# A change to a kernel

A Trainium2 kernel in Tile. Each change is traced through the code before it is run; then its result is given, and at the end why.

## The inputs

From the reference program:

~~~python
D_MODEL = 1024
BATCH = 1
SEQ = 512
DEPTH = 2
GRID_W = 64
CTX_LEN = 256
N_Q_HEADS = 8
N_KV_HEADS = 2
GQA_GROUP = N_Q_HEADS // N_KV_HEADS
HEAD_DIM = 128
ATTN_WIDTH = N_Q_HEADS * HEAD_DIM
KV_WIDTH = N_KV_HEADS * HEAD_DIM
ROPE_THETA = 10000.0
ROPE_FREQS = HEAD_DIM // 4
Q_BLOCK = 128
ATTN_SCALE = 1.0 / math.sqrt(HEAD_DIM)
GMLP_WIDTH = D_MODEL
GMLP_GROUPS = 4
GMLP_GROUP_DIM = GMLP_WIDTH // GMLP_GROUPS
CHUNK = 128
CONV_WIDTH = D_MODEL
CONV_KERNEL = 31
CONV_PAD = CONV_KERNEL // 2
N_BRANCHES = 3
D_FF = 4 * D_MODEL
EPS = 1e-6
Q_OFF = 0
K_OFF = Q_OFF + ATTN_WIDTH
V_OFF = K_OFF + KV_WIDTH
GU_OFF = V_OFF + KV_WIDTH
GV_OFF = GU_OFF + GMLP_WIDTH
CG_OFF = GV_OFF + GMLP_WIDTH
GATE_OFF = CG_OFF + 2 * CONV_WIDTH
IN_COLS = GATE_OFF + N_BRANCHES * D_MODEL
DEPTH_2 = 1
HEAD_DIM_2 = 64
GDN_HEADS = 6
GDN_CONV = 4
GDN_CHUNK = 64
GDN_WIDTH = GDN_HEADS * HEAD_DIM_2
NSA_HEADS = 6
NSA_KV_HEADS = 2
NSA_GROUP = NSA_HEADS // NSA_KV_HEADS
CMP_LEN = 32
WINDOW = 512
def setup_inputs(seed=0):
    out = dict(first_inputs(seed))
    for name, value in second_inputs(seed + 1).items():
        if name != "x":
            out[name + "_2"] = value
    return out
def setup_inputs(seed=0):
    import zlib
    import numpy as np
    out = dict(_drawn_inputs(seed))
    spreads = {}
    factors = {'ctx': 4.208,
     'q_norm_g': 8.0,
     'k_norm_g': 8.0,
     'conv_b': 7.147,
     'conv_norm_b': 8.0,
     'norm_mix_2': 5.479,
     'gdn_norm_2': 8.0,
     'nsa_q_norm_2': 8.0,
     'nsa_k_norm_2': 8.0,
     'cmp_pos_2': 6.276,
     'norm_ffn_2': 4.411}
    for name, (base, spread) in spreads.items():
        noise = np.random.default_rng([zlib.crc32(name.encode()), seed]).standard_normal(out[name].shape)
        drawn = base * np.exp(spread * noise) if base else spread * noise
        out[name] = __import__('jax').numpy.asarray(drawn.astype(out[name].dtype))
    for name, factor in factors.items():
        out[name] = (out[name] * factor).astype(out[name].dtype)
    return out
~~~

## The kernel

This version passes the check below. Parts that the changes do not touch are left out, as marked.

~~~python
import math
from contextlib import ExitStack
import numpy as np
import concourse.bass as bass
import concourse.tile as tile
from concourse import mybir
F32 = mybir.dt.float32
F32R = mybir.dt.float32r
AF = mybir.ActivationFunctionType
ALU = mybir.AluOpType
AX = mybir.AxisListType.X
PSUM = bass.MemoryType.PSUM
DRAM = bass.MemoryType.DRAM
P = 128
D = 1024
KT = 8
S = 512
NCTX = 256
EPS = 1e-6
CW = 256
Q0, K0, V0, GU0, GV0, CG0, CG1, GA0, GG0, GC0 = (
    0, 1024, 1280, 1536, 2560, 3584, 4608, 5632, 6656, 7680)
PC_MIXPRE, PC_MIXPOST, PC_FFPRE, PC_FFPOST, PC_CB, PC_CNG, PC_CNB, PC_GN = range(0, 64, 8)
# ... lines 24 to 29 left out
class FM:
    def __init__(self, b, n, T, dt, name, new=None):
        self.b, self.n, self.T, self.dt, self.name = b, n, T, dt, name
        self.new = new or b.t
        self.per = S // T
        self.tiles = {}
    def k(self, i):
        t = i // self.per
        if t not in self.tiles:
            self.tiles[t] = self.new(f"{self.name}{t}", self.dt)
        o = (i % self.per) * self.T
        return self.tiles[t][:, o:o + self.T]
class Cols:
    def __init__(self, fm, c0, c1):
        self.fm, self.c0, self.c1, self.T = fm, c0, c1, c1 - c0
    def k(self, i):
        return self.fm.k(i)[:, self.c0:self.c1]
class Tiles:
    def __init__(self, tiles):
        self.tiles, self.T = tiles, S
    def k(self, i):
        return self.tiles[i]
HALVES = ((0, 256), (256, 512))
NB = {"n": 5, "e": 2, "wr": 4, "wh": 4, "wl": 4, "gl": 3, "sm": 32, "t": 51}
class Parts:
    def __init__(self, b, n, T, dt, name, new=None):
        self.T = T
        self.parts = [FM(b, n, 256, dt, f"{name}{i}", new) for i in range(T // 256)]
    def cut(self, c0, c1):
        return [(self.parts[a // 256], a, a + 256) for a in range(c0, c1, 256)]
class Stream:
    def __init__(self, name, T, ctx):
        self.name, self.T, self.nt, self.ctx = name, T, T // P, ctx
        self.halves = HALVES if T == S else ((0, T),)
def advance(g, n=1):
    for _ in range(n):
# ... lines 66 to 68 left out
def interleave(a, b, na, nb):
    la = lb = True
    while la or lb:
        la = la and advance(a, na)
        lb = lb and advance(b, nb)
class Builder:
    def __init__(self, es, tc, I):
# ... lines 76 to 81 stand in the diff
        self.sp = ent(tc.tile_pool(name="sp", bufs=4))
        self.tp = ent(tc.tile_pool(name="tp", bufs=NB["t"]))
        self.dp = ent(tc.tile_pool(name="dp", bufs=1, space=DRAM))
        self.bg = []
        self.bg_rate = 0.0
        self.bg_acc = 0.0
        self.in_bg = False
    def nm(self, name):
        self.uid += 1
        return f"{name}_{self.uid}"
    def fy(self, name, dt=F32):
        return self.xp.tile([P, S], dt, tag="fy", bufs=self.nfy, name=self.nm(name))
    def t(self, name, dt=F32):
        return self.tp.tile([P, S], dt, tag="t", name=self.nm(name))
    def n(self, name, T=S, dt=F32):
        return self.sp.tile([P, S], dt, tag="n", bufs=NB["n"], name=self.nm(name))[:, 0:T]
    def e(self, name, T=S, dt=F32):
        return self.sp.tile([P, S], dt, tag="e", bufs=NB["e"], name=self.nm(name))[:, 0:T]
    def psum(self, name="g"):
        return self.ps.tile([P, 512], F32, tag="g", bufs=4, name=self.nm(name))
    def psum2(self, name="s"):
        if self.ps_y:
            return self.ps.tile([P, 512], F32, tag="y", bufs=4, name=self.nm(name))
        return self.ps.tile([P, 1024], F32, tag="s2", bufs=2, name=self.nm(name))
    def small(self, n, name="sm"):
        return self.sp.tile([P, 24], F32, tag="sm", bufs=NB["sm"], name=self.nm(name))[:, 0:n]
    def tick(self, w=1.0):
        if self.in_bg:
            return
        self.bg_acc += self.bg_rate * w
        while self.bg and self.bg_acc >= 1.0:
            self.bg_acc -= 1.0
            self.run_bg()
    def run_bg(self):
        self.in_bg = True
        self.bg.pop(0)()
        self.in_bg = False
    def flush_bg(self):
        while self.bg:
            self.run_bg()
        self.bg_acc = 0.0
    def keeping(self, load, passes=2, num=KT):
        kept = {}
        def run(number):
            n = NB["wh"] if number < passes - 1 else 0
            ks = list(range(num))[::-1] if number % 2 else list(range(num))
            for i, k in enumerate(ks):
                W = kept.pop(k, None)
                if W is None:
                    W = load(k)
                if i >= num - n:
                    kept[k] = W
# ... lines 134 to 141 stand in the diff
        lo = self.wp.tile([P, KT * P], F32R, tag="wl", bufs=NB["wl"], name=self.nm("wl"))[:, 0:n]
        nc.scalar.copy(hi, raw)
# ... lines 144 to 149 stand in the diff
        raw = self.wp.tile([P, KT * P], F32, tag="wr", bufs=NB["wr"], name=self.nm("wr"))
        nc.sync.dma_start(raw, ap)
        for u in range(2):
            hi, lo = self.t("wth", F32R), self.t("wtl", F32R)
            self.split(raw[:, u * S:(u + 1) * S], hi, lo)
            r += [[w[:, k * P:(k + 1) * P] for w in (hi, lo)] for k in range(4)]
        return r
    def mm3(self, ps, a, b, start, stop):
        mm = self.nc.tensor.matmul
        mm(ps, a[0], b[0], start=start, stop=False)
        mm(ps, a[0], b[1], start=False, stop=False)
        mm(ps, a[1], b[0], start=False, stop=stop)
    def gemm(self, ps, W, act, n=P, ks=range(KT), first=0, last=KT - 1):
# ... lines 163 to 172 stand in the diff
        for k in range(KT):
            self.mm3(ps, [x.k(k)[:, j * P:(j + 1) * P] for x in act], W[k], k == 0, k == KT - 1)
    def split(self, src, hi, lo):
        self.nc.scalar.copy(hi, src)
        self.nc.vector.tensor_sub(lo, src, hi.bitcast(F32))
    def colsum(self, acc, T, ps=None):
        ps = self.psum2("cs") if ps is None else ps
        for j in range(T // P):
            self.nc.tensor.matmul(ps[:, j:j + 1], acc[:, j * P:(j + 1) * P], self.ones, start=True, stop=True)
        return ps[:, :T // P]
    def rsqrt(self, ss, n, scale, post=None, rows=P):
        nc = self.nc
        v = self.small(n)[0:rows]
        nc.vector.tensor_scalar(v, ss, scale, EPS, op0=ALU.mult, op1=ALU.add)
        r = self.small(n)[0:rows]
        nc.gpsimd.tensor_tensor(r, v, self.mhalf[0:rows].to_broadcast([rows, n]), ALU.pow)
        if post is not None:
            r2 = self.small(n)[0:rows]
            nc.vector.tensor_scalar(r2, r, post, None, op0=ALU.mult)
            return r2
        return r
    def bcast(self, col, T, ps=None):
        ps = self.psum2("bc") if ps is None else ps
        for j in range(T // P):
            self.nc.tensor.transpose(ps[:, j * P:(j + 1) * P],
                                     col[:, j:j + 1].to_broadcast([P, P]), self.ident)
        return ps[:, :T]
    def add_sq(self, acc, src, k, tile, eng=None):
        nc = self.nc
        if k == 0:
            nc.scalar.activation(acc, src, AF.Square)
        else:
            sq = tile("sq", acc.shape[1])
            nc.scalar.activation(sq, src, AF.Square)
            (eng or nc.gpsimd).tensor_tensor(acc, acc, sq, ALU.add)
    def row_scale(self, acc, T):
        return self.rsqrt(self.colsum(acc, T), T // P, 1.0 / D)
    def norm_apply(self, x, T, bc, A, B, hi, lo, ks=range(KT)):
        nc = self.nc
        for k in ks:
            u = self.n("u", T)
            nc.vector.tensor_mul(u, x.k(k), bc)
            f = self.n("f", T)
            if B is None:
                nc.scalar.activation(hi.k(k), u, AF.Copy, scale=A[:, k:k + 1])
                nc.gpsimd.tensor_scalar(f, u, A[:, k:k + 1], 1.0, op0=ALU.mult, op1=ALU.mult)
            else:
                nc.scalar.activation(hi.k(k), u, AF.Identity, scale=A[:, k:k + 1], bias=B[:, k:k + 1])
                nc.gpsimd.tensor_scalar(f, u, A[:, k:k + 1], B[:, k:k + 1], op0=ALU.mult, op1=ALU.add)
            nc.vector.tensor_tensor(lo.k(k), f, hi.k(k).bitcast(F32), ALU.subtract)
    def new_act(self, T, name, n=KT):
        return [FM(self, n, T, F32R, name + "h"), FM(self, n, T, F32R, name + "l")]
    def load_x(self, dram, T, name):
        x = FM(self, KT, T, F32, name)
        per = S // T
        for k in range(0, KT, per):
# ... lines 229 to 234 stand in the diff
        for k in range(0, KT, 2):
            x.k(k)
            self.nc.sync.dma_start(x.tiles[k // 2].rearrange("p (k t) -> p k t", t=256),
                                   src[:, k:k + 2, i * 256:i * 256 + 256])
    def store_half(self, x, dram, i):
        T = dram.shape[1] // KT
        dst = dram.rearrange("p (k t) -> p k t", t=T)
        for k, t in x.tiles.items():
            self.nc.sync.dma_start(dst[:, 2 * k:2 * k + 2, i * 256:i * 256 + 256],
                                   t.rearrange("p (k t) -> p k t", t=256))
    def store_x(self, x, dram):
        for i, t in x.tiles.items():
            self.nc.sync.dma_start(dram[:, i * S:(i + 1) * S], t)
    def setup(self):
        nc, I = self.nc, self.I
# ... lines 250 to 258 left out
    def setup_layers(self, pool):
        nc, I = self.nc, self.I
# ... lines 261 to 263 left out
        sc = pool.tile([P, 2 * KT], F32, name="scc")
        nc.scalar.activation(sc, self.cc, AF.Silu)
        self.st = pool.tile([P, KT, 32], F32, name="adast")
# ... lines 267 to 269 left out
        for l in range(2):
# ... lines 271 to 273 left out
            self.mod.append(pool.tile([P, 12, 2, 4], F32, name=f"mod{l}"))
    def setup_rope(self):
        nc, I, pool = self.nc, self.I, self.lp
# ... lines 277 to 281 left out
        nc, I, pool = self.nc, self.I, self.xp
# ... lines 283 to 289 left out
    def ada_jobs(self, l, c0, c1):
        nc = self.nc
        jobs = []
# ... lines 293 to 296 left out
            raw = self.wp.tile([P, KT * P], F32, tag="wr", bufs=NB["wr"], name=self.nm("wr"))
# ... lines 298 to 307 left out
        def end(c):
# ... lines 309 to 318 left out
            del v[c]
        for c in range(c0, c1):
            for g in range(4):
                jobs.append(lambda c=c, g=g: chunk(c, g))
                if g == 1 and c > c0:
                    jobs.append(lambda c=c: end(c - 1))
            jobs.append(lambda c=c: row(c))
        return jobs + [lambda: None, lambda: end(c1 - 1)]
    def vec(self, l, i, s):
        return self.mod[l][:, 2 * i:2 * i + 2, s, :]
    def fold(self, l, s, i, pc, plus_one, name):
        nc = self.nc
        r = self.lp.tile([P, KT], F32, tag=f"fold{s}_{i}", bufs=2, name=self.nm(name))
        g = self.pcol[l][:, pc:pc + KT].rearrange("p (a b) -> p a b", b=4)
        nc.vector.scalar_tensor_tensor(r.rearrange("p (a b) -> p a b", b=4), self.vec(l, i, s),
                                       1.0 if plus_one else 0.0, g, op0=ALU.add, op1=ALU.mult)
        return r
    def shift(self, l, s, i, name):
        r = self.lp.tile([P, KT], F32, tag=f"shift{s}_{i}", bufs=2, name=self.nm(name))
# ... lines 338 to 346 stand in the diff
        nc.scalar.activation(a, ps, AF.Copy, scale=g)
        r = self.n("rr", T)
        nc.scalar.activation(r[0:64], ps[64:128], AF.Copy, scale=g[64:128])
        nc.scalar.activation(r[64:128], ps[0:64], AF.Copy, scale=g[0:64])
        nc.vector.tensor_mul(a, a, self.cos[:, t0:t0 + T])
# ... lines 352 to 390 stand in the diff
        W = len(kvs) * 256
        nk = W // P
        vt = [[v.k(j) for v in V] for (K, V) in kvs for j in range(2)]
        qs, work = {}, {}
        def project(hd, part):
            if part == 0:
                qs[hd] = [self.psum("q")[:, :T], self.win(l, Q0 + hd * P)]
                self.gemm(*qs[hd], h, ks=range(0, 4))
                return
            ps, w = qs[hd]
            self.gemm(ps, w, h, ks=range(4, 8))
            sq = self.n("hsq", T)
            nc.scalar.activation(sq, ps, AF.Square)
            if st.ctx:
                a = self.n("qa", T)
                nc.scalar.activation(a, ps, AF.Copy, scale=g)
            else:
                a = self.rope(ps, T, 0, g)
            q = [self.t("qh", F32R)[:, :T], self.t("ql", F32R)[:, :T]]
            self.split(a, *q)
            qs[hd] = [q, sq]
        def stats(hd):
            q, sq = qs[hd]
            ss = self.colsum(sq, T, self.psum("cs"))
            qs[hd] = [q, self.rsqrt(ss, st.nt, 1.0 / P, post=1.0 / math.sqrt(P))]
# ... lines 416 to 448 left out
        def values(hd, qp):
            PT = work.pop((hd, qp))
            kv = hd // 4
# ... lines 452 to 461 left out
        for t in range(first, n + lv):
# ... lines 463 to 465 left out
            if nqp == 2:
                if 0 <= hd < 8:
                    project(hd, part)
                if part == 0 and 0 <= hd - 1 < 8:
                    stats(hd - 1)
            else:
                if 0 <= hd < 8:
                    project(hd, 0)
                    project(hd, 1)
                if 0 <= hd - 1 < 8:
                    stats(hd - 1)
            if 0 <= t - lv < n:
                values(*units[t - lv])
            if 0 <= t - lt < n:
# ... lines 480 to 485 stand in the diff
        for k in range(n):
            self.split(x.k(k), r[0].k(k), r[1].k(k))
        return r
    def branch(self, st, l, h, act, wname, gate0, merged, ahead, out=None):
        nc, T = self.nc, st.T
        sg = FM(self, KT, T, F32, "sg")
        def gate(k):
            pg = self.psum("pg")[:, :T]
            self.gemm(pg, self.win(l, gate0 + k * P), h)
            nc.scalar.activation(sg.k(k), pg, AF.Sigmoid)
            self.tick()
        for k in range(ahead):
            gate(k)
# ... lines 499 to 505 stand in the diff
                nc.vector.tensor_mul(sg.k(k), pb, sg.k(k))
                nc.gpsimd.tensor_tensor(merged.k(k), merged.k(k), sg.k(k), ALU.add)
            if out:
                self.split(merged.k(k), out[0].k(k), out[1].k(k))
            self.tick()
            if k + ahead < KT:
                gate(k + ahead)
    def gmlp(self, st, l, h):
        nc, T = self.nc, st.T
        gv = [[self.t("gv") for _ in range(2)] for _ in range(st.nt)]
        ss = [self.small(4) for _ in range(st.nt)]
        for c in range(4):
            W = self.win_tok(l, GV0 + c * CW)
            for j in range(st.nt):
                ps = self.psum("gv")[:, :CW]
                self.gemm_tok(ps, W, h, j)
                o = (c % 2) * CW
                dst = gv[j][c // 2][:, o:o + CW]
                nc.scalar.activation(dst, ps, AF.Gelu_apprx_tanh)
                junk = self.e("junk", CW)
                nc.scalar.activation(junk, dst, AF.Square, accum_out=ss[j][:, c:c + 1])
                self.tick(0.5)
        for j in range(st.nt):
            s1 = self.small(1)
            nc.vector.tensor_reduce(s1, ss[j], AX, ALU.add)
            rs = self.rsqrt(s1, 1, 1.0 / D)
# ... lines 532 to 534 left out
        pend = None
# ... lines 536 to 549 left out
        for k in range(KT):
# ... lines 551 to 556 left out
            pend = (k, u)
        finish(*pend)
        return act
    def conv_jobs(self, st, l, h, Y):
        nc, T = self.nc, st.T
        pc = self.pcol[l]
        jobs = []
# ... lines 564 to 594 left out
    def conv_act_jobs(self, st, l, Y, act):
        nc, T = self.nc, st.T
# ... lines 597 to 606 left out
            nc.vector.tensor_scalar(mu, self.colsum(v["ss"], T), 1.0 / D, None, op0=ALU.mult)
            v["mu"] = mu
        def square():
            bc = self.bcast(v["mu"], T)
# ... lines 611 to 615 left out
        def scale():
            v["rs"] = self.row_scale(v["acc"], T)
        def bcast():
            v["bc"] = self.bcast(v["rs"], T)
        def apply(k):
            nc.vector.tensor_mul(Y.k(k), Y.k(k), v["bc"])
# ... lines 622 to 630 left out
    def acc(self, T, name="acc"):
        return self.sp.tile([P, 256], F32, tag="acc", bufs=4, name=self.nm(name))[:, 0:T]
    def norm_jobs(self, x, T, rs, A, B, hv):
        v = {}
        def step(k):
            if k == 0:
                v["bc"] = self.bcast(rs() if callable(rs) else rs, T)
            self.norm_apply(x, T, v["bc"], A, B, *hv, ks=(k,))
        return [lambda k=k: step(k) for k in range(KT)]
    def chain_jobs(self, y, T, acc, G, x, A, B, hv, done=None):
        nc = self.nc
        v = {}
        def a():
            v["r"] = self.row_scale(acc(), T)
        def b():
            bc = self.bcast(v["r"], T)
            v["acc"] = self.acc(T, "xacc")
            for k in range(KT):
                u = self.n("ru", T)
                nc.vector.tensor_mul(u, y.k(k), bc)
                nc.vector.scalar_tensor_tensor(x.k(k), u, G[:, k:k + 1], x.k(k), op0=ALU.mult, op1=ALU.add)
                self.add_sq(v["acc"], x.k(k), k, self.n, nc.vector if k == KT - 1 else None)
        def c():
            v["r"] = self.row_scale(v["acc"], T)
        def d():
            self.norm_apply(x, T, self.bcast(v["r"], T), A, B, *hv)
            if done:
                done()
        nop = lambda: None
        return [a, b, nop, nop, nop, c, d]
    def spread(self, jobs, units):
# ... lines 662 to 674 stand in the diff
            self.spread(conv, 45.0)
            merged = FM(self, KT, T, F32, "m" + st.name)
            act = self.new_act(T, "os")
            for k in range(KT):
                self.split(O.k(k), act[0].k(k), act[1].k(k))
            del O
            self.branch(st, l, h, lambda: act, "w_attn_o", GA0, merged, 4)
            self.setup_gmlp(l)
            act = self.gmlp(st, l, h)
            self.branch(st, l, h, lambda: act, "w_gmlp_o", GG0, merged, 2)
            self.flush_bg()
        act = self.new_act(T, "c")
        self.spread(self.conv_act_jobs(st, l, Y, act), None)
        self.run_bg()
        out = self.new_act(T, "m" + st.name)
        def rest():
            self.spread(jobs(), 7.0 if st.ctx else None)
            return act
        self.branch(st, l, h, rest, "w_conv_o", GC0, merged, KT, out)
        self.flush_bg()
        return out
    def ff(self, sts, hs, w1, w2, pre, tail, after, jobs=()):
# ... lines 697 to 707 left out
        def up(k, W, si, c0, c1):
            T, q, k = c1 - c0, k // KT, k % KT
            ps = self.psum("f1")[:, :T]
            self.gemm(ps, W, [Cols(x, c0, c1) for x in hs[si]])
            r = self.e("relu", T)
            nc.scalar.activation(r, ps, AF.Relu)
            cut = (lambda x: [(x, c0, c1)]) if q < 3 else (lambda x: x.cut(c0, c1))
            parts = list(zip(*(cut(x) for x in hidden(q)[si])))
            for (hi, a, b), _ in parts:
                o = slice(a, b) if q < 3 else slice(0, 256)
                nc.scalar.activation(hi.k(k)[:, o], r[:, a - c0:b - c0], AF.Square)
            nc.gpsimd.tensor_tensor(r, r, r, ALU.mult)
            for (hi, a, b), (lo, _, _) in parts:
                o = slice(a, b) if q < 3 else slice(0, 256)
                nc.vector.tensor_tensor(lo.k(k)[:, o], r[:, a - c0:b - c0], hi.k(k)[:, o].bitcast(F32), ALU.subtract)
        def down(q, hid, k, W, si, c0, c1, acc=None, first=False):
            T = c1 - c0
            ps = self.psum("f2")[:, :T]
            seg = (lambda x: Cols(x, c0, c1)) if q < 3 else (lambda x: x.parts[c0 // 256])
            if q:
                self.gemm(ps, W, [seg(x) for x in hid[si]])
            else:
                self.gemm(ps, W, [seg(x) for x in hid[si]], ks=range(KT)[::-1], first=KT - 1, last=0)
            for y, a, b in ys[si].cut(c0, c1):
                p = ps[:, a - c0:b - c0]
                if q == 0:
                    nc.scalar.copy(y.k(k), p)
                else:
                    nc.vector.tensor_add(y.k(k), p, y.k(k))
                if acc is not None:
                    self.add_sq(acc, y.k(k), not first, self.e)
# ... lines 739 to 750 stand in the diff
        def last(passes):
            load = self.keeping(lambda k: self.wload(w2(k, 3)), len(passes))
            for n, (si, a, b) in enumerate(passes):
                acc = self.acc(b - a, "facc")
                for i, (k, W) in enumerate(load(n)):
                    down(3, hids[3], k, W, si, a, b, acc, i == 0)
                    self.tick()
                self.spread(tail(si, a, b, ys[si].parts[a // 256], lambda acc=acc: acc), None)
        for q in range(4):
            for si in [list(range(len(sts)))] if q < 3 else [[s] for s in range(len(sts))][::-1]:
                for k in range(KT + extra if q < 2 else q * KT, (q + 1) * KT):
                    W = self.wload(w1(k))
                    for s in si:
                        up(k, W, s, 0, sts[s].T)
                    self.tick()
                if q == 3 and si != [0]:
                    last([(si[0], 0, sts[si[0]].T)])
            if q < 3:
                hid = hids.pop(q)
                for k in range(KT):
                    W = self.wload(w2(k, q))
                    for si, st in enumerate(sts):
                        down(q, hid, k, W, si, 0, st.T)
                    self.tick()
                del hid
        self.flush_bg()
        last([(0, *c) for c in HALVES])
        del hids[3]
        after()
        self.flush_bg()
    def first_block(self):
# ... lines 782 to 792 stand in the diff
            for k in range(KT):
                self.add_sq(acc, x.k(k), k, self.n, nc.vector)
            r = self.row_scale(acc, T)
# ... lines 796 to 857 stand in the diff
                acc = self.acc(256, "wacc")
                for n, (k, W) in enumerate(load(i)):
                    ps = self.psum("wo")[:, :256]
                    self.gemm(ps, W, [Cols(m, c0, c1) for m in mg])
                    nc.scalar.copy(y.k(k), ps)
                    self.add_sq(acc, y.k(k), n, self.e)
                    self.tick()
                pre = self.chain_jobs(y, 256, lambda acc=acc: acc, G1[0], x, A2[0], B2[0],
                                      [Cols(z, c0, c1) for z in h2[0]],
                                      lambda x=x, i=i: self.store_half(x, dst, i))
# ... lines 868 to 873 stand in the diff
                s, i = sts[si].ctx, c0 // 256
                x = FM(self, KT, 256, F32, f"xn{s}{i}")
                if s:
                    self.load_half(x, dram["c1"], 0)
                else:
                    self.load_half(x, dram[f"x{2 * l + 1}"], i)
                if s not in h:
                    h[s] = self.new_act(sts[si].T, "hb" if last else "hn")
                hv = [Cols(z, c0, c1) for z in h[s]]
                if last:
                    return self.chain_jobs(y, T, acc, G2[s], x, self.nm2, None, hv,
                                           lambda: self.store_half(x, dram["x4"], i))
                An, Bn = self.fold(1, s, 1, PC_MIXPRE, True, "A"), self.shift(1, s, 0, "B")
                return self.chain_jobs(y, T, acc, G2[s], x, An, Bn, hv,
                                       None if s else lambda: self.store_half(x, dram["x2"], i))
            def after():
                if last:
                    self.project_pre(h[0])
                    return
# ... lines 893 to 899 stand in the diff
            del h2
            if not last:
                kvs = [kvs[0], kvs[1], kvs["c"]]
        return h[0], dram["x4"]
    def setup2(self):
        nc, I, pool = self.nc, self.I, self.bp
# ... lines 906 to 940 left out
        nc.scalar.activation(y, ps, AF.Copy, scale=col(3))
# ... lines 942 to 951 left out
        for hd in range(2):
# ... lines 953 to 959 left out
    def nsa_q(self, ps, t):
        nc = self.nc
        sq = self.n("nsq")
# ... lines 963 to 970 left out
    def nsa_q_stats(self, t):
        nc = self.nc
        tp = self.psum2("nqt")
        sq = self.nsq.pop(t)
# ... lines 975 to 1039 left out
    def project_pre(self, h):
        I = self.I
# ... lines 1042 to 1045 left out
        for c0, c1 in HALVES:
# ... lines 1047 to 1059 left out
    def project_first(self, h):
        I = self.I
# ... lines 1062 to 1071 left out
        nc, I = self.nc, self.I
# ... lines 1073 to 1095 left out
    def k_tok(self, h):
# ... lines 1097 to 1100 left out
        W = [[w[:, k * n:(k + 1) * n] for w in Wc] for Wc in self.Wk for k in range(Wc[0].shape[1] // n)]
        for j in range(4):
# ... lines 1103 to 1105 left out
            sq = self.e("ksq", CW)
            nc.scalar.activation(sq, ps[:, :CW], AF.Square)
            ss = self.small(4)
# ... lines 1109 to 1112 left out
    def kv_tok(self, h):
# ... lines 1114 to 1116 left out
        W = self.wload_tok(self.I["w_in2t"])
        for j in range(4):
# ... lines 1119 to 1121 left out
            if j % 2:
# ... lines 1123 to 1126 left out
                nc.scalar.activation(self.ksx[:, 32:] if x == 0 else self.kwf, tp, AF.Copy,
                                     scale=self.c["c2"][:, 37 + x:38 + x])
                yield
    def compress(self, i):
# ... lines 1131 to 1135 left out
        for hd in range(2):
# ... lines 1137 to 1145 left out
                raw = self.wp.tile([P, KT * P], F32, tag="wr", bufs=NB["wr"], name=self.nm("cw1"))
# ... lines 1147 to 1155 left out
        tp = self.psum2("hidT")
# ... lines 1157 to 1162 left out
        for hd in range(2):
# ... lines 1164 to 1170 left out
        sq = self.n("csq")[0:31, 0:P]
        nc.scalar.activation(sq, po, AF.Square)
        ss = self.small(2)[0:31]
# ... lines 1174 to 1178 left out
        tp = self.psum2("kcT")[:, 0:31]
        nc.tensor.transpose(tp, kc, self.ident[0:31, 0:31])
        nc.scalar.activation(self.ksx[:, 0:31], tp, AF.Copy, scale=c["c2"][:, 39:40])
    def gdn_prep(self):
# ... lines 1183 to 1189 left out
        def rows(p):
            tps = {}
            for what in "kqv":
# ... lines 1193 to 1201 left out
                sq = self.n("gsq")
                nc.scalar.activation(sq, tp, AF.Square)
                ss = self.small(8)
# ... lines 1205 to 1268 left out
    def gdn_inverse(self):
# ... lines 1270 to 1281 left out
        def mm4(ps, a, b):
            for x in range(4):
                xs = slice(x * P, (x + 1) * P)
# ... lines 1285 to 1361 left out
    def gdn_scan(self):
        nc, c = self.nc, self.c
        h64 = lambda a: a.rearrange("p (a b) -> p a b", b=64)
        bc = lambda a: a.unsqueeze(2).to_broadcast([a.shape[0], a.shape[1], 64])
# ... lines 1366 to 1370 left out
        state = lambda: self.bp.tile([P, 384], F32, tag="S", bufs=3, name=self.nm("S"))
        St = state()
        nc.gpsimd.memset(St, 0.0)
        oT, late = {}, {}
        def out1(j, po):
            o = oT[j] = self.t("oT")[:, 0:384]
            nc.vector.tensor_mul(h64(o), h64(po[:, 0:384]), bc(self.rq[:, j, :]))
            sq = self.n("osq", 384)
            nc.scalar.activation(sq, o, AF.Square)
            ss = self.small(6)
# ... lines 1381 to 1426 left out
    def out2(self, k, src):
        hi, lo = self.t("y2h", F32R), self.t("y2l", F32R)
        self.split(src, hi, lo)
        self.y2[0][k], self.y2[1][k] = hi, lo
    def nsa(self):
# ... lines 1432 to 1437 left out
        def scores(n, i):
# ... lines 1439 to 1445 left out
            if i == 0:
# ... lines 1447 to 1451 left out
                sc, sk, sw = s[:, 0:32], s[:, 32:160], s[:, 160:288]
            else:
# ... lines 1454 to 1457 left out
                sc, sk, sw = s[:, 0:32] if o else None, s[:, o:o + w], s2[:, 0:w]
# ... lines 1459 to 1569 left out
    def second_block(self, h, xin, out):
        nc, I = self.nc, self.I
        sx = Stream("x", S, 0)
        xd = self.dp.tile([P, KT * S], F32, name="x5")
        self.y2 = [{}, {}]
        with self.tc.tile_pool(name="bp", bufs=1) as self.bp:
# ... lines 1576 to 1581 left out
        h2 = self.new_act(S, "h4")
        pre = []
        load = self.keeping(lambda k: self.wload(I["w_out2"][k, 0]))
        for i, (c0, c1) in enumerate(HALVES):
# ... lines 1586 to 1595 left out
            def scale(acc=acc, v=v):
# ... lines 1597 to 1601 left out
            pre = [scale, apply]
# ... lines 1603 to 1614 left out
        with self.tc.tile_pool(name="ff2", bufs=1) as self.xp:
            self.ff([sx], [h2], lambda n: I["w_ff1_2"][n, 0], lambda n, q: I["w_ff2_2"][n, q], pre, tail,
                    lambda: None)
def build(tc, I, out):
    with ExitStack() as es:
        b = Builder(es, tc, I)
        b.setup()
        with tc.tile_pool(name="lp", bufs=1) as lp:
            b.ps_y = False
            with tc.tile_pool(name="ps", bufs=4, space=PSUM) as b.ps:
# ... lines 1625 to 1627 left out
        with tc.tile_pool(name="ps2", bufs=4, space=PSUM) as b.ps:
# ... lines 1629 to 1645 left out
    T, N = x.shape
# ... lines 1647 to 1655 left out
def layout(i):
# ... lines 1657 to 1678 left out
    qkv, z, ba, q, kv, gate, u = np.split(w, [1152, 1536, 1548, 1932, 2700, 2718], axis=1)
# ... lines 1680 to 1707 left out
    same = (a[:, None] // 64) == (a[None] // 64)
# ... lines 1709 to 1712 left out
    sc = (a % 64)[:, None] - np.arange(64)[None]
# ... lines 1714 to 1729 left out
    for g, wd in enumerate((2, 4, 8, 16)):
# ... lines 1731 to 1747 left out
~~~

## The check

Each version is built for the chip and then run in the instruction-level simulator with its race detector on. The run must end, and the outputs must be finite and agree with the reference within bounds. A version can fail by a data race, a semaphore race, a deadlock, NaN or inf, wrong values, a read of memory that it has not written, or a refusal by the build. The simulator fills memory that was never written with NaN and refuses most reads of bytes that still belong to an earlier tile. Tile gives a tile its slot at its first write; tiles of one tag take their slots in the order in which the code first writes them, while other ready work may be reordered; a deadlock over slots is found when the kernel is built.

## Change 1, to the kernel above

~~~diff
--- before.py
+++ after.py
@@ -76,6 +76,7 @@
         self.tc, self.nc, self.I = tc, tc.nc, I
         self.uid = 0
         self.wcount = self.pool_share = 0
+        self.wmode, self.wd = None, {}
         ent = es.enter_context
         self.cp = ent(tc.tile_pool(name="cp", bufs=1))
         self.wp = ent(tc.tile_pool(name="wp", bufs=2))
@@ -134,8 +135,16 @@
                 yield k, W
                 del W
         return run
-    def wload(self, ap, n=KT * P):
+    def wload(self, ap, n=KT * P, key=None):
         nc = self.nc
+        if key and self.wmode == "load":
+            self.wcount += 1
+            r = []
+            for u, tag in enumerate(("wr", "wr") if self.wcount % 3 == 0 else ("wh", "wl")):
+                w = self.wp.tile([P, KT * P], F32R, tag=tag, bufs=NB[tag], name=self.nm(tag))[:, 0:n]
+                nc.sync.dma_start(w.bitcast(F32), self.wd[key][u][:, 0:n])
+                r.append(w)
+            return r
         raw = self.wp.tile([P, KT * P], F32, tag="wr", bufs=NB["wr"], name=self.nm("wr"))[:, 0:n]
         nc.sync.dma_start(raw, ap)
         hi = self.wp.tile([P, KT * P], F32R, tag="wh", bufs=NB["wh"], name=self.nm("wh"))[:, 0:n]
@@ -144,6 +153,10 @@
         self.wcount += 1
         eng = nc.gpsimd if self.pool_share and self.wcount % self.pool_share == 0 else nc.vector
         eng.tensor_tensor(lo, raw, hi.bitcast(F32), ALU.subtract)
+        if key and self.wmode == "store" and key not in self.wd:
+            self.wd[key] = [self.dp.tile([P, KT * P], F32, name=self.nm("wd")) for _ in range(2)]
+            for w, d in zip((hi, lo), self.wd[key]):
+                nc.sync.dma_start(d[:, 0:n], w.bitcast(F32))
         return hi, lo
     def wload_t(self, ap):
         nc, r = self.nc, []
@@ -163,10 +176,10 @@
         for k in ks:
             w = W[k] if len(W) == KT else [w[:, k * n:(k + 1) * n] for w in W]
             self.mm3(ps, w, [x.k(k) for x in act], k == first, k == last)
-    def wload_tok(self, ap):
+    def wload_tok(self, ap, key=None):
         r = []
         for u in range(2):
-            W = self.wload(ap[u])
+            W = self.wload(ap[u], key=key and key + (u,))
             r += [[w[:, k * CW:(k + 1) * CW] for w in W] for k in range(4)]
         return r
     def gemm_tok(self, ps, W, act, j):
@@ -229,6 +242,18 @@
             x.k(k)
             self.nc.sync.dma_start(x.tiles[k // per], dram[:, k * T:(k + per) * T])
         return x
+    def put_away(self, x):
+        d = {}
+        for i, t in x.tiles.items():
+            d[i] = self.dp.tile([P, S], F32, name=self.nm("away"))
+            self.nc.sync.dma_start(d[i], t.bitcast(F32))
+        def back(n=x.n, T=x.T, name=x.name):
+            y = FM(self, n, T, F32R, name)
+            for i, a in d.items():
+                y.k(i * y.per)
+                self.nc.sync.dma_start(y.tiles[i].bitcast(F32), a)
+            return y
+        return back
     def load_half(self, x, dram, i):
         T = dram.shape[1] // KT
         src = dram.rearrange("p (k t) -> p k t", t=T)
@@ -338,9 +363,9 @@
         self.nc.vector.tensor_copy(r.rearrange("p (a b) -> p a b", b=4), self.vec(l, i, s))
         return r
     def win(self, l, c0):
-        return self.wload(self.I["w_in"][l, c0 // P, 0])
+        return self.wload(self.I["w_in"][l, c0 // P, 0], key=("w_in", l, c0))
     def win_tok(self, l, c0):
-        return self.wload_tok(self.I["w_in_t"][l, (c0 - GV0) // CW if c0 >= GV0 else 4])
+        return self.wload_tok(self.I["w_in_t"][l, (c0 - GV0) // CW if c0 >= GV0 else 4], ("w_in_t", l, c0))
     def rope(self, ps, T, t0, g):
         nc = self.nc
         a = self.n("ra", T)
@@ -352,39 +377,50 @@
         nc.gpsimd.tensor_tensor(r, r, self.sin[:, t0:t0 + T], ALU.mult)
         nc.vector.tensor_add(a, a, r)
         return a
-    def kv(self, st, l, h, c0, c1):
-        nc, T = self.nc, c1 - c0
-        hv = [Cols(x, c0, c1) for x in h]
+    def kv(self, l, parts):
+        nc = self.nc
         g = self.pcol[l][:, PC_KN:PC_KN + 1]
-        K, V = self.new_act(T, "k" + st.name, 2), self.new_act(256, "v" + st.name, T // P)
-        pend = []
+        r, pend = [], []
+        hv = [[Cols(x, c0, c1) for x in h] for _, h, c0, c1 in parts]
+        for i, (st, h, c0, c1) in enumerate(parts):
+            T = c1 - c0
+            r.append([(self.new_act(256, "k" + st.name, 2), self.new_act(256, "v" + st.name, 2))
+                      for _ in range(T // 256)])
+        Wk = [None, None]
         for m in range(2):
-            ps = self.psum("k")[:, :T]
-            self.gemm(ps, self.win(l, K0 + m * P), hv)
-            sq = self.n("ksq", T)
-            nc.scalar.activation(sq, ps, AF.Square)
-            if st.ctx:
-                a = self.n("ka", T)
-                nc.scalar.activation(a, ps, AF.Copy, scale=g)
-            else:
-                a = self.rope(ps, T, c0, g)
-            pend.append((a, sq))
-            self.tick()
+            Wk[m] = self.win(l, K0 + m * P)
+            for i, (st, h, c0, c1) in enumerate(parts):
+                T = c1 - c0
+                ps = self.psum("k")[:, :T]
+                self.gemm(ps, Wk[m], hv[i])
+                sq = self.n("ksq", T)
+                nc.scalar.activation(sq, ps, AF.Square)
+                if st.ctx:
+                    a = self.n("ka", T)
+                    nc.scalar.activation(a, ps, AF.Copy, scale=g)
+                else:
+                    a = self.rope(ps, T, c0, g)
+                pend.append((i, m, T, a, sq))
+                self.tick()
         W = self.win_tok(l, V0)
-        for j in range(T // P):
-            ps = self.psum("v")[:, :CW]
-            self.gemm_tok(ps, W, hv, j)
-            self.split(ps, V[0].k(j), V[1].k(j))
-            if j == 0:
-                ss = [self.colsum(sq, T) for _, sq in pend]
-                rs = [self.rsqrt(x, T // P, 1.0 / P) for x in ss]
-            self.tick()
-        for m, (a, sq) in enumerate(pend):
-            bc = self.bcast(rs[m], T)
+        ss = None
+        for i, (st, h, c0, c1) in enumerate(parts):
+            for j in range((c1 - c0) // P):
+                ps = self.psum("v")[:, :CW]
+                self.gemm_tok(ps, W, hv[i], j)
+                V = r[i][j // 2][1]
+                self.split(ps, V[0].k(j % 2), V[1].k(j % 2))
+                if ss is None:
+                    ss = [self.colsum(sq, T) for _, _, T, _, sq in pend]
+                    rs = [self.rsqrt(x, p[2] // P, 1.0 / P) for x, p in zip(ss, pend)]
+                self.tick()
+        for x, (i, m, T, a, sq) in zip(rs, pend):
+            bc = self.bcast(x, T)
             nc.vector.tensor_mul(a, a, bc)
-            self.split(a, K[0].k(m), K[1].k(m))
-        return K, V
-    def attention(self, st, l, h, kvs, fill=()):
+            for u, (K, _) in enumerate(r[i]):
+                self.split(a[:, u * 256:u * 256 + 256], K[0].k(m), K[1].k(m))
+        return [kv for x in r for kv in x]
+    def attention(self, st, l, h, kvs, fill=(), beside=()):
         nc, T, nqp = self.nc, st.T, st.nt // 2
         g = self.pcol[l][:, PC_QN:PC_QN + 1]
         O = FM(self, KT, T, F32, "o" + st.name)
@@ -480,6 +516,10 @@
                 turn(*units[t - lt])
             if t in (-1, 0) and fill:
                 fill.pop(0)()
+            if beside:
+                beside.pop(0)()
+        for j in beside:
+            j()
         return O
     def split_fm(self, x, n, T, name):
         r = self.new_act(T, name, n)
@@ -499,7 +539,7 @@
         act = act()
         for k in range(KT):
             pb = self.psum("pb")[:, :T]
-            self.gemm(pb, self.wload(self.I[wname][l, k, 0]), act)
+            self.gemm(pb, self.wload(self.I[wname][l, k, 0], key=(wname, l, k)), act)
             if wname == "w_attn_o":
                 nc.vector.tensor_mul(merged.k(k), pb, sg.k(k))
             else:
@@ -662,13 +702,13 @@
         self.flush_bg()
         self.bg = list(jobs)
         self.bg_rate = len(self.bg) / units + 1e-6 if units else 1.0
-    def mixer(self, st, l, h, kvs, early=(), jobs=lambda: ()):
+    def mixer(self, st, l, h, kvs, early=(), jobs=lambda: (), beside=()):
         nc, T = self.nc, st.T
         with self.tc.tile_pool(name=f"mx{st.name}{l}", bufs=1) as self.xp:
             Y = FM(self, KT, T, F32, "y" + st.name)
             conv = self.conv_jobs(st, l, h, Y)
             fill, conv = conv[:2], conv[2:]
-            O = self.attention(st, l, h, kvs, fill)
+            O = self.attention(st, l, h, kvs, fill, beside)
             n = len(conv) // (len(early) + 1)
             for i, j in enumerate(early):
                 conv.insert((n + 1) * (i + 1) - 1, j)
@@ -739,12 +779,9 @@
         extra = len(sts) == 1
         self.spread(pre, None)
         load = self.keeping(lambda k: self.wload(w1(k)), num=KT + extra)
-        for n, (c0, c1) in enumerate(HALVES):
+        for n, (si, c0, c1) in enumerate([(0, *c) for c in HALVES] if extra else [(0, 0, S), (1, 0, NCTX)]):
             for k, W in load(n):
-                for si in range(1, len(sts)):
-                    if not n:
-                        up(k, W, si, 0, sts[si].T)
-                up(k, W, 0, c0, c1)
+                up(k, W, si, c0, c1)
                 self.tick()
             if n == 0:
                 self.spread(jobs, 45.0)
@@ -782,11 +819,11 @@
         nc, I = self.nc, self.I
         sx, sc = Stream("x", S, 0), Stream("c", NCTX, 1)
         dram = {n: self.dp.tile([P, KT * (S if n[0] == "x" else NCTX)], F32, name=n)
-                for n in ("x1", "x2", "x3", "x4", "c1", "yc")}
+                for n in ("x1", "x2", "x3", "x4", "c1")}
         jobs = self.ada_jobs(0, 0, 4)
         for j in jobs[:-1]:
             j()
-        ci = self.load_x(I["ctxT"], NCTX, "ci")
+        ci, xi = self.load_x(I["ctxT"], NCTX, "ci"), self.load_x(I["xT"], S, "xi")
         rs = {}
         def stats(s, x, T):
             acc = self.n("acc", T)
@@ -796,62 +833,38 @@
             rs[s] = self.lp.tile([P, T // P], F32, name=f"rs{s}")
             nc.vector.tensor_copy(rs[s], r)
         stats(1, ci, NCTX)
+        stats(0, xi, S)
         jobs[-1]()
         self.setup_rope()
         h, kvs = {}, []
         for l in range(2):
             last = l == 1
-            A = [self.fold(l, s, 1, PC_MIXPRE, True, "A") for s in range(2)]
-            B = [self.shift(l, s, 0, "B") for s in range(2)]
             if not last:
-                h[1] = self.new_act(NCTX, "hc")
+                A = [self.fold(l, s, 1, PC_MIXPRE, True, "A") for s in range(2)]
+                B = [self.shift(l, s, 0, "B") for s in range(2)]
+                h[1], h[0] = self.new_act(NCTX, "hc"), self.new_act(S, "hx")
                 self.norm_apply(ci, NCTX, self.bcast(rs[1], NCTX), A[1], B[1], *h[1])
-                del ci
-                kvc = self.kv(sc, l, h[1], 0, NCTX)
-                self.pool_share = 2
-                xs = {}
-                def more():
-                    xs["x"] = self.load_x(I["xT"], S, "xi")
-                    return [lambda: stats(0, xs["x"], S)]
-                mg = self.mixer(sc, l, h[1], [kvc], jobs=more)
-                xi = xs.pop("x")
-                self.pool_share = 0
-                h[0] = self.new_act(S, "hx")
-                self.spread(self.norm_jobs(xi, S, rs[0], A[0], B[0], h[0]), 7.0)
-                y = FM(self, KT, NCTX, F32, "yc")
-                self.run_bg()
-                for k in range(KT):
-                    ps = self.psum("woc")[:, :NCTX]
-                    self.gemm(ps, self.wload(I["w_out"][l, k, 0]), mg)
-                    nc.scalar.copy(y.k(k), ps)
-                    self.tick()
-                self.flush_bg()
-                self.store_x(y, dram["yc"])
-                del xi, y
-                kvs = [self.kv(sx, l, h[0], *c) for c in HALVES] + [kvc]
+                self.norm_apply(xi, S, self.bcast(rs[0], S), A[0], B[0], *h[0])
+                del ci, xi
+                kvc, = self.kv(l, [(sc, h[1], 0, NCTX)])
+                away = [self.put_away(x) for x in h.pop(1) + kvc[0] + kvc[1]]
+                kvs = self.kv(l, [(sx, h[0], 0, S)]) + [kvc]
+                self.wmode = "store"
             late = {}
             h2, sts = [], [sx]
-            def context():
+            def folds():
                 late["G1"] = [self.fold(l, s, 2, PC_MIXPOST, False, "G1") for s in range(2)]
                 late["A2"] = [self.fold(l, s, 4, PC_FFPRE, True, "A2") for s in range(2)]
                 late["B2"] = [self.shift(l, s, 3, "B2") for s in range(2)]
                 late["G2"] = [self.fold(l, s, 5, PC_FFPOST, False, "G2") for s in range(2)]
-                if last:
-                    return ()
-                y, x = self.load_x(dram["yc"], NCTX, "yc"), self.load_x(I["ctxT"], NCTX, "xc")
-                acc = self.acc(NCTX, "cacc")
-                for k in range(KT):
-                    self.add_sq(acc, y.k(k), k, self.n)
-                h2.append(self.new_act(NCTX, "hc2"))
-                sts.append(sc)
-                return self.chain_jobs(y, NCTX, lambda: acc, late["G1"][1], x, late["A2"][1], late["B2"][1],
-                                       h2[0], lambda: self.store_x(x, dram["c1"]))
-            mg = self.mixer(sx, l, h[0], kvs, self.ada_jobs(0, 4, 12) if not last else (), context)
+                return ()
+            mg = self.mixer(sx, l, h[0], kvs, self.ada_jobs(0, 4, 12) if not last else (), folds)
+            h.pop(0)
             G1, A2, B2, G2 = (late[n] for n in ("G1", "A2", "B2", "G2"))
             h2.insert(0, self.new_act(S, "hx2"))
             src, dst = (I["xT"] if l == 0 else dram["x2"]), dram[f"x{2 * l + 1}"]
             pre = []
-            load = self.keeping(lambda k: self.wload(I["w_out"][l, k, 0]))
+            load = self.keeping(lambda k: self.wload(I["w_out"][l, k, 0], key=("w_out", l, k)))
             for i, (c0, c1) in enumerate(HALVES):
                 x, y = FM(self, KT, 256, F32, f"xm{i}"), FM(self, KT, 256, F32, f"yx{i}")
                 self.load_half(x, src, i)
@@ -868,6 +881,27 @@
                 if i == 0:
                     self.spread(pre, None)
             del x, y, mg
+            if not last:
+                self.wmode = "load"
+                sts.append(sc)
+                away = [f() for f in away]
+                h[1], kvc = away[0:2], (away[2:4], away[4:6])
+                del away
+                self.bg = []
+                mg = self.mixer(sc, l, h[1], [kvc], beside=list(pre))
+                del h[1], kvc
+                x, y = self.load_x(I["ctxT"], NCTX, "xc"), FM(self, KT, NCTX, F32, "yc")
+                acc = self.acc(NCTX, "cacc")
+                for k in range(KT):
+                    ps = self.psum("woc")[:, :NCTX]
+                    self.gemm(ps, self.wload(I["w_out"][l, k, 0], key=("w_out", l, k)), mg)
+                    nc.scalar.copy(y.k(k), ps)
+                    self.add_sq(acc, y.k(k), k, self.e)
+                h2.append(self.new_act(NCTX, "hc2"))
+                pre = self.chain_jobs(y, NCTX, lambda acc=acc: acc, G1[1], x, A2[1], B2[1], h2[1],
+                                      lambda x=x: self.store_x(x, dram["c1"]))
+                del x, y, mg
+                self.wmode = None
             h, kvs, xn = {}, {}, {}
             def tail(si, c0, c1, y, acc):
                 T = c1 - c0
@@ -893,7 +927,7 @@
                 for key, st, c in (("c", sc, (0, NCTX)), (0, sx, HALVES[0]), (1, sx, HALVES[1])):
                     if key == 1:
                         self.flush_bg()
-                    kvs[key] = self.kv(st, 1, h[st.ctx], *c)
+                    kvs[key], = self.kv(1, [(st, h[st.ctx], *c)])
             with self.tc.tile_pool(name=f"ff{l}", bufs=1) as self.xp:
                 self.ff(sts, h2, lambda n: I["w_ff1"][l, n, 0], lambda n, q: I["w_ff2"][l, n, q], pre, tail, after,
                         self.ada_jobs(1, 0, 12) if not last else ())
~~~

### Trace

1. Hunks in order.
 - `__init__`: adds `wmode`, `wd`.
 - `wload`: gains `key`; load mode DMAs saved pairs into tags `wr` or `wh`/`wl`; store mode DMAs hi and lo to DRAM tiles in `dp`.
 - `wload_tok`: a `(u,)` key suffix.
 - `put_away`: copies F32R `t` tiles to DRAM, and `back` reloads them.
 - `win`, `win_tok`, `branch`: pass keys.
 - `kv`: takes a list of parts and returns 256-column (K, V) pairs.
 - `attention`, `mixer`: `beside` jobs.
 - `ff`: two passes, image at 512 then context at 256, when two streams exist.
 - `first_block`: both inputs normalised first, image mixer before context mixer, context weights reloaded, `yc` removed.

2. DRAM tile identity. `dp` has `bufs=1`, so do the new tiles share one slot? They carry `name=self.nm("wd")` and `name=self.nm("away")`, each unique through `uid`. The passing dictionary creates `x1`, `x2`, `x3` and `x4` in one comprehension with only `name=` differing, and they hold different tensors at once. A distinct name therefore gives a distinct tile.

3. Is every key written before load mode reads it? Store mode starts after `kvs = ...`, so the K and V weights are not saved. The context mixer does not call `kv`, because its `kvc` comes from `away`. Image attention calls `win(l, Q0 + hd * P)` for eight heads; gates use GA0, GG0 and GC0; `gmlp` uses `win_tok(l, GV0 + c * CW)`, giving keys with u=0 and 1; branches use `(wname, l, k)`. Conv jobs are built by the same function for both streams and drained by `flush_bg` before the image mixer ends. The bodies of `conv_jobs` and part of `gmlp` are left out, but nothing printed makes their weight set depend on the stream. For `w_out`, `keeping` loads k=0..7 in pass 0, so all eight are saved; pass 1 reloads the four that were not kept, and `key not in self.wd` skips a second store. Shape n is 1024 both ways.

4. Load mode slots. With `wcount % 3 == 0` two `wr` tiles are taken out of 4; otherwise one `wh` and one `wl` out of 4 each. `wload_tok` holds two loads: at most two `wr` plus one pair, or two pairs. No `keeping` is active in load mode, since `load` for `w_out` has finished. The loads that are still to be read when another is issued fit in those slots, so no cycle closes.

5. DMA legality. `nc.sync.dma_start(w.bitcast(F32), self.wd[key][u][:, 0:n])` has F32 on both sides. The Trainium skill's DMA page says a float32r destination always casts and that casting needs the GpSimd queue; the bitcast avoids that. The bytes were rounded by `nc.scalar.copy` or by a vector write to F32R before saving, so the values return unchanged. The Trainium skill does not say that a matmul inspects how its F32R operand was written.

6. `kv` by hand, image, parts=[(sx, h0, 0, 512)]. `r[0]` holds two pairs, each K with n=2, T=256 (one tile for hi, one for lo), and V alike. For m=0 the `n` tiles are sq0, a0, r0; for m=1 they are sq1, a1, r1. Five slots hold sq0, a0, r0, sq1, a1, and r1 takes r0's slot, whose last reader is the add before `pend.append`. The psum for K is 512 fp32, one bank. V: j=0,1 go to `r[0][0]`, j=2,3 to `r[0][1]`, index `j % 2`. At j=0 two colsums use the two `s2` slots, both drained by `rsqrt`. Then `a[:, u*256:u*256+256]` is split into pair u at row m. `kvs` is [half 0, half 1, kvc], the former order. For c=(256,512) in layer 1, rope gets t0=256 and one pair is returned, which `kvs[key], =` unpacks.

7. `away` order: `h.pop(1)` gives hi, lo; `kvc[0]` K hi, lo; `kvc[1]` V hi, lo. Reload: `away[0:2]`, `(away[2:4], away[4:6])`. `back` creates tile i through `y.k(i * y.per)` with per=2. K has one tile, index 0. This matches. The copies are DRAM tiles whose write-then-read order Tile tracks.

8. Does `beside` finish image half 1 before use? After the `w_out` loop, `pre` is the chain for i=1: a, b, three nops, c, d. Half 0's chain was spread at rate 1.0 and the eight ticks of pass 1 run all seven jobs, so `self.bg = []` drops nothing. In context attention one job runs per trip and `for j in beside: j()` runs any remainder. Job d writes `h2[0]` columns 256:512 and stores x to `x1`. `ff` reads `h2[0]` at 0:512 later, and `load_half(x, dram["x1"], i)` later still.

9. Slots of `t` (51) at context attention. `h2[0]` 16, x and y of half 1 4+4, `away` 12: 36. The image `mg` (16) could make 52, but its last readers, the half 1 gemms, precede the reloads, so a reload may wait and then proceed. Job b is in the second trip and frees y, leaving 32; x stays until d, in the seventh. Before that come q pairs (two per head, about three heads), one O tile and any Y tiles from `fill`: about 40 to 44. The tiles of `turn`/`work` are in left-out lines, so the total cannot be closed there; with 256 keys they are smaller than for the image's 768. This is the tightest place printed.

10. Other tags during `beside`: `n` holds one sq carried by `qs[hd]`, plus u, f or sq, within five. `acc` holds the half 1 `wacc` and `xacc`, within four. `bcast` in d takes one `s2` slot and all its readers are issued inside the same job, so later score tiles wait only on earlier work.

11. Later phases of the context mixer. Gate stage before conv: `h2[0]` 16, h 8, Y 4, merged 4, sg 4, act 8: 44. Output tiles (8) are first written after all gates, when h is done: 16 + 4 + 4 + 8 + 8 = 40. At the start: ci, xi 12, hc 8, hx 16, kvc 4, image K/V 8: 48, with inputs already releasing.

12. `ff`, layer 0. Context `pre` runs in pass 0: eight ticks run a to d, so `h2[1]` is written before pass 1 calls `up(k, W, 1, 0, 256)`. `t` use, if hidden tiles are there: 16 + 16 + 8 + 8 = 48, then 24 + 24 = 48 after x and y are released. In layer 1 `extra` is true and the passes equal the old halves. `c1` is stored with T=256 per k, as `load_half(x, dram["c1"], 0)` expects.

13. Modulation readiness: `folds` runs in the image's `rest()`, after `flush_bg` has drained the `ada_jobs(0, 4, 12)` inserted among the conv jobs. The context uses G1[1], A2[1], B2[1] afterwards, from the same dictionary. In layer 1 no A or B is needed, because h came from `tail`. `h.pop(0)` precedes only a rebinding of `h`.

14. Weighing. No definite fault appeared. The remaining danger is a slot cycle in `t` during context attention (step 9), whose deciding lines are partly absent, followed by an unseen builder rule on F32R operands filled by DMA. The riskiest new access is the load of saved weights, closed by `if key and self.wmode == "store" and key not in self.wd`, which fills every key in the image mixer first. The forecast is that it passes.

Verdict before the run: it passes the check (chance of passing: 75 in 100).

### Result

The version passed the check. It also gave the right result on a Trainium2 chip.

## Why change 1 passed

A near version deadlocked:

~~~text
DeadlockException: Deadlock detected!
Tile sg2_1182_5560 (needed by I-5561, InstActivation from kernel.py::523) is waiting for a slot of tag 't' of pool 'tp' (bufs=51); all of that tag's slots are held by gh0_1039_4813, gh1_1052_4879, gh2_1064_4936, gh3_1077_4997, gh4_1089_5058, gh5_1116_5198, gh6_1128_5259, gh7_1133_5282, gl0_1040_4814, gl1_1053_4880, gl2_1065_4937, gl3_1078_4998, gl4_1090_5059, gl5_1117_5199, gl6_1129_5260, gl7_1134_5283, hxh0_95_414, hxh1_99_422, hxh2_103_430, hxh3_107_438, hxh4_111_446, hxh5_115_454, hxh6_119_462, hxh7_123_470, hxl0_96_417, hxl1_100_425, hxl2_104_433, hxl3_108_441, hxl4_112_449, hxl5_116_457,  [cut]
[cut]
~~~

From that version to this one:

~~~diff
--- before.py
+++ after.py
@@ -243,4 +243,16 @@
             self.nc.sync.dma_start(x.tiles[k // per], dram[:, k * T:(k + per) * T])
         return x
+    def put_away(self, x):
+        d = {}
+        for i, t in x.tiles.items():
+            d[i] = self.dp.tile([P, S], F32, name=self.nm("away"))
+            self.nc.sync.dma_start(d[i], t.bitcast(F32))
+        def back(n=x.n, T=x.T, name=x.name):
+            y = FM(self, n, T, F32R, name)
+            for i, a in d.items():
+                y.k(i * y.per)
+                self.nc.sync.dma_start(y.tiles[i].bitcast(F32), a)
+            return y
+        return back
     def load_half(self, x, dram, i):
         T = dram.shape[1] // KT
@@ -836,8 +848,5 @@
                 del ci, xi
                 kvc, = self.kv(l, [(sc, h[1], 0, NCTX)])
-                hd = [self.dp.tile([P, KT * NCTX], F32, name=f"hc{i}") for i in range(2)]
-                for x, d in zip(h.pop(1), hd):
-                    for i, t in x.tiles.items():
-                        nc.sync.dma_start(d[:, i * S:(i + 1) * S], t.bitcast(F32))
+                away = [self.put_away(x) for x in h.pop(1) + kvc[0] + kvc[1]]
                 kvs = self.kv(l, [(sx, h[0], 0, S)]) + [kvc]
                 self.wmode = "store"
@@ -876,9 +885,7 @@
                 self.wmode = "load"
                 sts.append(sc)
-                h[1] = [FM(self, KT, NCTX, F32R, f"hc{p}") for p in "hl"]
-                for x, d in zip(h[1], hd):
-                    for i in range(4):
-                        x.k(2 * i)
-                        nc.sync.dma_start(x.tiles[i].bitcast(F32), d[:, i * S:(i + 1) * S])
+                away = [f() for f in away]
+                h[1], kvc = away[0:2], (away[2:4], away[4:6])
+                del away
                 self.bg = []
                 mg = self.mixer(sc, l, h[1], [kvc], beside=list(pre))
~~~

The rule comes from the code and the message: tag `t` has 51 slots, and a tile still to be read keeps its slot.

The stretch where the near version stuck is the image's gmlp branch in layer 0. Live there are hx (16), the gmlp result gh/gl (16), `merged` (8) and up to 8 of Y: 48. `branch` runs with `ahead` 2 and reads sg0 before it issues gate 2, so two gates are live, three at most while sg0 is being released: 50 or 51.

The context mixer now comes after the image mixer and reads `kvc` again. The line that keeps the count down is `away = [self.put_away(x) for x in h.pop(1) + kvc[0] + kvc[1]]`: the four K and V tiles also go to DRAM, so their last SBUF reader before the reload is the image's attention.

The near version put away only hc. Its four `kvc` tiles had to stay through this branch, up to 54 with two gates. Its message fits: sg2 waits for tag `t`, with gh0 to gh7, gl0 to gl7 and hx tiles among the holders. The list is cut before any `kvc` tile, but the printed code keeps those four for the later context mixer; the job bodies that first write Y are left out, so Y's share of the slots is likely, not shown.

In the old kernel the context mixer ran first, so nothing read `kvc` after the image's attention.

The trace in hindsight. Step 9 came nearest: it suspected slots of `t`, but in the context's attention. No step counted the image's gmlp branch, where the near version stuck.

False, step 9: "This is the tightest place printed". Its own 40 to 44 lies under the 48 of steps 11 and 12, and the image's gmlp branch can reach 50 or 51.

False, step 14: "which fills every key in the image mixer first". The eight `w_out` keys are stored in the `w_out` loop after that mixer, as step 3 says.

False as worded, step 13: "`h.pop(0)` precedes only a rebinding of `h`". In layer 0 `h[1]` is set, read by the context mixer and deleted in between; what holds is that `h[0]` is not read again before the rebinding.

The other sums hold when recounted. Steps 3, 9 and 12 rested on left-out lines. The pass settles, for this build, step 9's slot doubt and the DMA-filled F32R operands; the chip run also gave the right result.

To carry over. When a phase is moved so that its operands must outlive another phase, add the tiles kept for it to that other phase's fullest point, tag by tag, and not only to the moved phase itself.
